# A change to a kernel

A Trainium2 kernel in raw Bass. Each change is traced through the code before it is run; then its result is given, and at the end why.

## The inputs

From the reference program:

~~~python
D_MODEL = 1024
BATCH = 1
SEQ = 256
DEPTH = 2
EPS = 1e-6
HEAD_DIM = 64
ATT_HEADS = 4
ATT_WIDTH = ATT_HEADS * HEAD_DIM
DILATED_PATTERNS = ((128, 1), (512, 4), (2048, 16))
ATT_BLOCK = 128
REL_BUCKETS = 32
REL_MAX_DISTANCE = 2048
GLA_HEADS = 4
GLA_DK = 64
GLA_DV = 128
GLA_RANK = 16
GLA_TAU = 16.0
GLA_CHUNK = 64
CONV_CH = 256
CONV_WIDTH = 3
MIX_WIDTH = ATT_WIDTH + GLA_HEADS * GLA_DV + CONV_CH
SPLIT_SIZES = (ATT_WIDTH, ATT_WIDTH, ATT_WIDTH,
               GLA_HEADS * GLA_DK, GLA_HEADS * GLA_DK,
               GLA_HEADS * GLA_DV, GLA_HEADS * GLA_DV,
               GLA_RANK,
               CONV_CH, CONV_CH, CONV_CH)
IN_COLS = 3 * ATT_WIDTH + 2 * GLA_HEADS * GLA_DK + 2 * GLA_HEADS * GLA_DV + GLA_RANK + 3 * CONV_CH
FFN_DENSE = 2816
N_EXPERTS = 8
TOP_K = 2
FFN_EXPERT = 3584
N_DENSE = (DEPTH + 1) // 2
N_MOE = DEPTH // 2
kernel_name = "hybrid_dilated_gla_shortconv_moe"
_drawn_inputs = setup_inputs
def setup_inputs(seed: int = 0) -> dict:
    key = jax.random.key(seed)
    ks = jax.random.split(key, 20)
    f32 = jnp.float32
    def nrm(k, shape, fan_in):
        return jax.random.normal(k, shape, f32) * fan_in ** -0.5
    def gain(k, shape):
        return 1.0 + 0.02 * jax.random.normal(k, shape, f32)
    return {
        "x": jax.random.normal(ks[0], (BATCH, SEQ, D_MODEL), f32),
        "w_mix_in": nrm(ks[1], (DEPTH, D_MODEL, IN_COLS), D_MODEL),
        "w_mix_out": nrm(ks[2], (DEPTH, MIX_WIDTH, D_MODEL), MIX_WIDTH),
        "g_mix": gain(ks[3], (DEPTH, D_MODEL)),
        "rel_bias": 0.2 * jax.random.normal(ks[4], (REL_BUCKETS, ATT_HEADS), f32),
        "gla_w_gate": nrm(ks[5], (DEPTH, GLA_RANK, GLA_HEADS * GLA_DK), GLA_RANK),
        "gla_b_gate": 0.1 * jax.random.normal(ks[6], (DEPTH, GLA_HEADS * GLA_DK), f32),
        "gla_g_norm": gain(ks[7], (DEPTH, GLA_DV)),
        "conv_w": nrm(ks[8], (DEPTH, CONV_WIDTH, CONV_CH), CONV_WIDTH),
        "g_ffn": gain(ks[9], (DEPTH, D_MODEL)),
        "ffn_w1": nrm(ks[10], (N_DENSE, D_MODEL, FFN_DENSE), D_MODEL),
        "ffn_w3": nrm(ks[11], (N_DENSE, D_MODEL, FFN_DENSE), D_MODEL),
        "ffn_w2": nrm(ks[12], (N_DENSE, FFN_DENSE, D_MODEL), FFN_DENSE),
        "moe_router": nrm(ks[13], (N_MOE, D_MODEL, N_EXPERTS), D_MODEL),
        "moe_w1": nrm(ks[14], (N_MOE, N_EXPERTS, D_MODEL, FFN_EXPERT), D_MODEL),
        "moe_w3": nrm(ks[15], (N_MOE, N_EXPERTS, D_MODEL, FFN_EXPERT), D_MODEL),
        "moe_w2": nrm(ks[16], (N_MOE, N_EXPERTS, FFN_EXPERT, D_MODEL), FFN_EXPERT),
        "g_final": gain(ks[17], (D_MODEL,)),
    }
def setup_inputs(seed=0):
    import zlib
    import numpy as np
    out = dict(_drawn_inputs(seed))
    spreads = {}
    factors = {}
    for name, (base, spread) in spreads.items():
        noise = np.random.default_rng([zlib.crc32(name.encode()), seed]).standard_normal(out[name].shape)
        drawn = base * np.exp(spread * noise) if base else spread * noise
        out[name] = __import__('jax').numpy.asarray(drawn.astype(out[name].dtype))
    for name, factor in factors.items():
        out[name] = (out[name] * factor).astype(out[name].dtype)
    return out
~~~

## The kernel

This version passes the check below. Parts that the changes do not touch are left out, as marked.

~~~python
from contextlib import ExitStack
import numpy as np
import concourse.bass as bass
from concourse import mybir
F32 = mybir.dt.float32
F32R = mybir.dt.float32r
I32 = mybir.dt.int32
U8 = mybir.dt.uint8
ALU = mybir.AluOpType
ACT = mybir.ActivationFunctionType
AX = mybir.AxisListType.X
ds = bass.ds
P = 128
D = 1024
SEQ = 256
NT = SEQ // P
KD = D // P
EPS = 1e-6
WARM = (0, 0, 6, 2)
DEPTH = 2
HD = 64
NH = 4
DV = 128
RANK = 16
CONV = 256
EXPERTS = 8
F_DENSE = 2816
F_EXPERT = 3584
FC = 512
BLOCK = 2048
LEVELS = 7
CAP = P
FAR = -1.0e30
DILATED_PATTERNS = ((128, 1), (512, 4), (2048, 16))
REL_BUCKETS = 32
REL_MAX_DISTANCE = 2048
C_AQ, C_AK, C_AV = 0, 256, 512
C_GQ, C_GK, C_GV, C_GR = 768, 1024, 1280, 1792
C_LR, C_IN, C_B, C_C = 2304, 2320, 2576, 2832
MIX_IN = [(C_AV, 256, 0, 8),
# ... lines 41 to 46 left out
OUT_ROWS = [0, 768, 256, 512]
N_IN = len(MIX_IN)
N_MIX = N_IN + len(OUT_ROWS)
DENSE_FULL = F_DENSE // FC
HALF = F_DENSE - DENSE_FULL * FC
N_DENSE_BLOCKS = 6 * DENSE_FULL + 3
BASE = [0, N_MIX + N_DENSE_BLOCKS]
DENSE0 = N_MIX
MOE0 = BASE[1] + N_MIX
CHUNKS = F_EXPERT // FC
PER_EXPERT = 6 * CHUNKS
SLOTS = 6
RAW_FIXED = 3
K_ID, K_LEV, K_IOTA, K_DOWN = 0, P, P + 9 * P, P + 10 * P
K_COLS = K_DOWN + 16
def block_size(n):
    m = n - BASE[1] if n >= BASE[1] else n
    if m < N_IN:
        return MIX_IN[m][1] * MIX_IN[m][3]
    return BLOCK
def raw_plan():
    slot, use, before, count, last = {}, {}, {}, [0] * SLOTS, [None] * SLOTS
    for n in range(MOE0 + 2 * PER_EXPERT):
        m = n - BASE[1] if n >= BASE[1] else n
        s = (m + 1) % RAW_FIXED if m < N_MIX else (m - N_MIX) % SLOTS
        slot[n], before[n] = s, last[s]
        count[s] += 1
        use[n], last[s] = count[s], n
    return slot, use, before
def shape_constants():
# ... lines 77 to 81 left out
        half = 1 << level
# ... lines 83 to 89 left out
    c[:, K_DOWN:K_DOWN + 16] = np.tile(np.arange(EXPERTS, 0, -1), 2)
# ... lines 91 to 101 left out
def trunk(nc, x_in, w_mix_in, w_mix_out, g_mix, rel_bias, gla_w_gate, gla_b_gate, gla_g_norm, conv_w,
# ... lines 103 to 106 left out
    with ctx:
        at = [(nc.sbuf_base + 31) // 32 * 32]
        def place(name, cols, dt=F32, offset=None):
            size = 1 if dt == U8 else 4
            where = at[0] if offset is None else offset
            t = nc.alloc_sbuf_tensor_at(name, [P, cols], dt, offset=where)
            if offset is None:
                at[0] += (cols * size + 31) // 32 * 32
            return t
# ... lines 116 to 118 left out
        x = place("x", NT * D)
        h_at = at[0]
        h = place("h", NT * D)
        f_at = at[0]
        f_hi = place("f_hi", KD * SEQ, F32R)
        f_lo = place("f_lo", KD * SEQ, F32R)
        consts = place("consts", K_COLS)
        masks = place("masks", LEVELS * P, U8)
        small = place("small", 224)
        router_hi = place("router_hi", 64, F32R)
        router_lo = place("router_lo", 64, F32R)
        arena = at[0]
        gv = place("gv", NT * NH * DV, offset=h_at)
        gr = place("gr", NT * NH * DV, offset=h_at + 4096)
        g_row = place("g_row", D)
        ffn_arena = at[0]
# ... lines 135 to 138 left out
        bias0 = place("bias0", NH * P)
# ... lines 140 to 145 left out
        log_a = place("log_a", 512)
        decay = place("decay", 512)
        scores = place("scores", 1024)
        cross = place("cross", 512)
        cin = place("cin", 512)
        cy = place("cy", 512)
        glr = place("glr", 256)
        w_gate = place("w_gate", 512)
        mix_end = at[0]
        base = {t: o for t, o in (("qT", ffn_arena), ("bias0", ffn_arena + 4 * 2048))}
        pT = place("pT", 1536, offset=base["qT"])
        qk_level = place("qk_level", 2048, offset=base["bias0"])
        go = place("go", 1024, offset=base["bias0"] + 4 * 2048)
        z_a = place("z_a", 512, offset=base["bias0"] + 4 * 2048 + 3 * 2048 + 4 * 2048)
        z_b = place("z_b", 512, offset=base["bias0"] + 4 * 2048 + 3 * 2048 + 5 * 2048)
        setup_hot = place("setup_hot", 512, offset=base["bias0"] + 4 * 2048)
        setup_rel = place("setup_rel", 8, offset=base["bias0"] + 5 * 2048)
        setup_wide = place("setup_wide", NH * P, offset=base["bias0"] + 6 * 2048)
        setup_bias = place("setup_bias", NH * 512, offset=base["bias0"] + 4 * 2048 + 3 * 2048)
        setup_masks = place("setup_masks", LEVELS * P, I32, offset=base["bias0"] + 4 * 2048 + 3 * 2048 + 4 * 2048)
        setup_router = place("setup_router", 64, offset=base["bias0"] + 5 * 2048 + 256)
        at[0] = ffn_arena
        raw += [place(f"raw{i}", BLOCK) for i in range(RAW_FIXED, SLOTS)]
        gate_out = [place(f"gate_out{i}", FC) for i in range(2)]
        gT_at = at[0]
        gT_hi = [place(f"gT_hi{i}", FC, F32R) for i in range(2)]
        gT_lo = [place(f"gT_lo{i}", FC, F32R) for i in range(2)]
# ... lines 173 to 202 left out
        bank = [ctx.enter_context(nc.psum_tensor(f"bank{i}", [P, 512], F32)) for i in range(8)]
        bias_dram = nc.dram_tensor("bias_by_distance", [P, NH * 512], F32).ap()
        def sem(name):
            return ctx.enter_context(nc.semaphore(name))
        raw_full = [sem(f"raw_full{i}") for i in range(SLOTS)]
        hi_ready, lo_ready, block_used = sem("hi_ready"), sem("lo_ready"), sem("block_used")
        x_loaded = [sem(f"x_loaded{t}") for t in range(NT)]
        consts_loaded, tables_loaded, params_loaded = sem("consts_loaded"), sem("tables_loaded"), sem("params_loaded")
        hot_loaded, first_gains, gains_loaded = sem("hot_loaded"), sem("first_gains"), sem("gains_loaded")
        gate_loaded = sem("gate_loaded")
        bias_ps, bias_sb, bias_stored, bias_loaded = (sem(n) for n in ("bias_ps", "bias_sb", "bias_stored", "bias_loaded"))
        ones_set, power_set, router_split = sem("ones_set"), sem("power_set"), sem("router_split")
        masks_set, c_ps = sem("masks_set"), sem("c_ps")
        x_ready, squares, means, roots, h_ready = (sem(n) for n in ("x_ready", "squares", "means", "roots", "h_ready"))
        hT_ps, hT_hi, hT_ready = sem("hT_ps"), sem("hT_hi"), sem("hT_ready")
        q_ps, glr_ps, gq_ps, z_ps = (sem(n) for n in ("q_ps", "glr_ps", "gq_ps", "z_ps"))
        qk_sb, glr_sb, cin_sb, gqk_sb, av_sb, ln_sb = (sem(n) for n in ("qk_sb", "glr_sb", "cin_sb", "gqk_sb", "av_sb", "ln_sb"))
        log_ready, e_ps, decay_sb, level_sb, s_ps, s_sb = (sem(n) for n in ("log_ready", "e_ps", "decay_sb", "level_sb", "s_ps", "s_sb"))
        att_ps, logits_sb, top_sb, exp_sb, prob_ready = (sem(n) for n in ("att_ps", "logits_sb", "top_sb", "exp_sb", "prob_ready"))
# ... lines 222 to 235 left out
        rel_set = sem("rel_set")
        act_step, dve_step = sem("act_step"), sem("dve_step")
        stored = sem("stored")
        def ident():
            return consts[:, K_ID:K_ID + P]
        def lev(i):
            return consts[:, K_LEV + i * P:K_LEV + (i + 1) * P]
        def quarter(f, j, t):
            return f[:, 4 * j * SEQ:4 * (j + 1) * SEQ].rearrange("p (k s) -> p k s", k=4)[:, :, t * P:(t + 1) * P]
        def four(b):
            return b[:].rearrange("p (k s) -> p k s", k=4)
        block = ctx.enter_context(nc.Block())
        def expert_block(t, k):
            return t * PER_EXPERT + (MOE0 + k)
        def turned(c):
            return 2 * (c % 2) if c < CHUNKS - 1 else 2
        def hidden(engine, c, t, i, turn):
            if t == 0:
                engine.wait_ge((h1_ps, h3_ps)[i], turn + (c + 1))
            else:
                per = 2 if c < DENSE_FULL else 1
                engine.wait_ge(block_used, 6 * turn + (DENSE0 + 6 * c + per * (i + 1)))
        @block.sync
        def _(sp):
            def fill(n, src, rows, cols, turn=0, per=0, uses=0):
                s = raw_slot[n]
                before = n - SLOTS if n >= MOE0 + 4 or per == PER_EXPERT else raw_before[n]
                dst = raw[s][:, 0:rows * cols].rearrange("p (k c) -> p k c", k=rows)
                until = None if before is None else sp.lower_val(per * turn + before + 1)
                load = sp.dma_start(dst, src)
                if until is not None:
                    load.wait_op(lo_ready, until, "sem-ge")
                load.then_inc(raw_full[s], 16)
            def ktiles(w):
                return w.rearrange("(k p) c -> p k c", p=P)
            def mixer(l):
                b = BASE[l]
                w = ktiles(w_mix_in[l])
                for i, (c, nc_, k, nk) in enumerate(MIX_IN):
                    if l == 0 and i == 3:
                        sp.dma_start(consts[:, P:], consts_in[:, P:]).then_inc(tables_loaded, 16)
                    fill(b + i, w[:, k:k + nk, c:c + nc_], nk, nc_)
                wo = w_mix_out[l]
                for i, r in enumerate(OUT_ROWS):
                    fill(b + N_IN + i, ktiles(wo[r:r + 2 * P, :]), 2, D)
            def dense_chunk(c, turn):
                n = DENSE0 + 6 * c
                cols = ds(turn * FC + c * FC, FC)
                for i, w in enumerate((ffn_w1, ffn_w3)):
                    for k in range(2):
                        if c == 0 and i == 1 and k == 1:
                            sp.wait_ge(mix_ready, 4)
                        fill(n + 2 * i + k, ktiles(w[0])[:, 4 * k:4 * k + 4, cols], 4, FC, turn, 6)
                for k in range(2):
                    rows = ffn_w2[0][ds(turn * FC + (c * FC + 2 * P * k), 2 * P), :]
                    fill(n + 4 + k, ktiles(rows), 2, D, turn, 6)
# ... lines 292 to 305 left out
            def fill_up(n, e, turn, t, c, i):
                for k in range(2):
                    src = (moe_w1, moe_w3)[i][0].rearrange("e (k p) c -> p e k c", p=P)
                    src = src[:, ds(turn + e, 1), 4 * k:4 * k + 4, c * FC:(c + 1) * FC]
                    fill(n + k, src.rearrange("p e k c -> p (e k) c"), 4, FC, t, PER_EXPERT)
            def fill_w2(n, e, turn, t, c, k):
                src = moe_w2[0].rearrange("e (k p) c -> p e k c", p=P)
                src = src[:, ds(turn + e, 1), 4 * c + 2 * k:4 * c + 2 * k + 2, :]
                fill(n, src.rearrange("p e k c -> p (e k) c"), 2, D, t, PER_EXPERT)
            def sweep_experts(sweep):
                if sweep:
                    for i in range(2):
                        fill_up(MOE0 + 2 * i, 0, 0, EXPERTS * sweep, 0, i)
                with sp.Fori(0, EXPERTS - 1) as e:
                    expert(sweep, 0, turn=e)
                expert(sweep, EXPERTS - 1, last=True)
# ... lines 322 to 345 left out
            sweep_experts(0)
            sp.wait_ge(count_sb, 1)
            count = sp.value_load(most_int[0:1, 0:1], min_val=0, max_val=SEQ)
            with sp.If(count > CAP):
                sweep_experts(1)
            for t in range(NT):
                sp.wait_ge(h_ready, 8 + t + 1)
                sp.dma_start(out[0, t * P:(t + 1) * P, :], h[:, t * D:(t + 1) * D]).then_inc(stored, 16)
            sp.wait_ge(stored, 16 * NT)
        @block.gpsimd
        def _(pool):
            def gains(row):
                pool.dma_start(g_row[:], bass.AP(tensor=row.tensor, offset=row.offset, ap=[[0, P], [1, D]])
                               ).then_inc(gains_loaded, 16)
            def gate_weights(l):
                g = w_gate[:, 0:256]
                pool.dma_start(g[0:RANK, :], gla_w_gate[l]).then_inc(gate_loaded, 16)
                pool.dma_start(g[RANK:RANK + 1, :], gla_b_gate[l:l + 1, :]).then_inc(gate_loaded, 16)
            def bias_tiles(l):
                for i, (tile_, n) in enumerate(((bias0, P), (bias1, 2 * P))):
                    src = bass.AP(tensor=bias_dram.tensor, offset=255 - P * i, ap=[[NH * 512 - 1, P], [512, NH], [1, n]])
                    pool.dma_start(tile_[:].rearrange("p (h s) -> p h s", h=NH), src).then_inc(bias_loaded, 16)
            def root(i):
                for t in range(NT):
                    pool.wait_ge(means, 2 * i + t + 1)
                    nc.gpsimd.tensor_tensor(rs[:, t:t + 1], ms[:, t:t + 1], power[:, 0:1], ALU.pow).then_inc(roots, 1)
            nc.gpsimd.memset(power, -0.5).then_inc(power_set, 1)
            pool.wait_ge(power_set, 1)
            pool.dma_start(setup_hot[0:REL_BUCKETS + 1, :], onehot_in).then_inc(hot_loaded, 16)
            pool.dma_start(setup_rel[0:REL_BUCKETS, 0:NH], rel_bias).then_inc(hot_loaded, 16)
            root(0)
            pool.dma_start(setup_masks[:], masks_in).then_inc(params_loaded, 16)
            pool.dma_start(conv_k, conv_w).then_inc(params_loaded, 16)
            pool.dma_start(gnorm, gla_g_norm).then_inc(params_loaded, 16)
            pool.dma_start(setup_router[:].rearrange("p (k e) -> p k e", k=KD),
                           moe_router[0].rearrange("(k p) e -> p k e", p=P)).then_inc(params_loaded, 16)
            pool.wait_ge(ones_set, 3)
            gate_weights(0)
            pool.wait_ge(bias_sb, NH)
            pool.dma_start(bias_dram, setup_bias[:]).then_inc(bias_stored, 16)
            pool.wait_ge(bias_stored, 16)
            bias_tiles(0)
            def head_roots(l):
                pool.wait_ge(ms8_sb, l + 1)
                nc.gpsimd.tensor_tensor(rs8, ms8, power, ALU.pow).then_inc(rs8_sb, 1)
            pool.wait_ge(power_set, 1)
            pool.wait_ge(h_ready, 2)
            gains(g_ffn[0])
            head_roots(0)
            root(1)
            pool.wait_ge(h_ready, 4)
            gains(g_mix[1])
            root(2)
            pool.wait_ge(x_ready, 4)
            pool.wait_ge(ones_set, 4)
            gate_weights(1)
            bias_tiles(1)
            pool.wait_ge(h_ready, 6)
            gains(g_ffn[1])
            head_roots(1)
            root(3)
            pool.wait_ge(h_ready, 8)
            gains(g_final)
            root(4)
        @block.scalar
        def _(act):
            def split(n, turn=0, per=0):
                s, w = raw_slot[n], n % SLOTS
                size = block_size(n)
                act.wait_ge(raw_full[s], 16 * (per // SLOTS) * turn + 16 * raw_use[n])
                if n >= SLOTS:
                    act.wait_ge(block_used, per * turn + n - SLOTS + 1)
                nc.scalar.copy(whi[w][:, 0:size], raw[s][:, 0:size]).then_inc(hi_ready, 1)
            def norm_squares(i, t):
                act.wait_ge(x_ready, 2 * (i - 1) + t + 1) if i else act.wait_ge(x_loaded[t], 16)
                nc.scalar.activation(h[:, t * D:(t + 1) * D], x[:, t * D:(t + 1) * D], ACT.Square,
                                     accum_out=sq[:, t:t + 1]).then_inc(squares, 1)
            def turn_hi(i, t):
                for j in range(2):
                    act.wait_ge(hT_ps, 4 * i + 2 * t + j + 1)
                    nc.scalar.copy(quarter(f_hi, j, t), four(bank[2 * t + j])).then_inc(hT_hi, 1)
            step = [0]
            def link(ins):
                step[0] += 1
                ins.then_inc(act_step, 1)
                act.wait_ge(act_step, step[0])
# ... lines 432 to 474 left out
                def level_decay(i):
                    act.wait_ge(e_ps, 8 * l + i + 1)
                    act.wait_ge(level_sb, 8 * l + i) if 8 * l + i else None
                    nc.scalar.activation(decay[:], bank[(4, 7)[i % 2]][:], ACT.Exp).then_inc(decay_sb, 1)
# ... lines 479 to 521 left out
            def d_silu(c, t, turn=0, width=FC):
                hidden(act, c, t, 0, turn)
                nc.scalar.activation(gate_out[t][:, 0:width], bank[2 * t][:, 0:width], ACT.Silu).then_inc(silu_sb, 1)
            def d_gT(c, t, turn=0, width=FC):
                act.wait_ge(gT_ps, 2 * turn + 2 * c + t + 1)
                nc.scalar.copy(gT_hi[t][:, 0:width], bank[2 * t][:, 0:width]).then_inc(gT_h, 1)
# ... lines 528 to 555 left out
            def e_silu_(c, t):
                act.wait_ge(block_used, expert_block(t, 6 * c if c else 2))
                nc.scalar.activation(gate_out[c % 2][:], bank[2 * (c % 2)][:], ACT.Silu).then_inc(e_silu, 1)
            def e_gT_hi_(c, u):
                act.wait_ge(e_gT_ps, u + c + 1)
                nc.scalar.copy(e_gT_hi[:], bank[turned(c)][:]).then_inc(e_gT_h, 1)
            def gathered(v):
                for j in range(2):
                    act.wait_ge(xe_ps, v + j + 1)
                    nc.scalar.copy(xe_hi[:, 512 * j:512 * (j + 1)], bank[6 + j][:]).then_inc(xe_h, 1)
            def pick_turned(v):
                act.wait_ge(pickT_ps, v + 1)
                nc.scalar.copy(pickT[:], bank[3][:, 0:NT * P]).then_inc(pickT_sb, 1)
# ... lines 569 to 571 left out
                def sp_(k):
                    split(MOE0 + k, t, PER_EXPERT)
# ... lines 574 to 651 left out
        def _(dve):
            step = [0]
            def link(ins):
                step[0] += 1
                ins.then_inc(dve_step, 1)
                dve.wait_ge(dve_step, step[0])
            def split(n, turn=0, per=0):
                s, w = raw_slot[n], n % SLOTS
                size = block_size(n)
                dve.wait_ge(hi_ready, per * turn + n + 1)
                nc.vector.tensor_tensor(wlo[w][:, 0:size], raw[s][:, 0:size], whi[w][:, 0:size].bitcast(F32),
                                        ALU.subtract).then_inc(lo_ready, 1)
            def rest(dst, src, hi, sem_in, value, sem_out):
                dve.wait_ge(sem_in, value)
                nc.vector.tensor_tensor(dst, src, hi.bitcast(F32), ALU.subtract).then_inc(sem_out, 1)
            def norm_row(i, t):
                dve.wait_ge(squares, 2 * i + t + 1)
                nc.vector.tensor_scalar(ms[:, t:t + 1], sq[:, t:t + 1], 1.0 / D, EPS, ALU.mult, ALU.add).then_inc(means, 1)
                dve.wait_ge(roots, 2 * i + t + 1)
                dve.wait_ge(gains_loaded, 16 * i) if i else dve.wait_ge(first_gains, 16)
                nc.vector.scalar_tensor_tensor(h[:, t * D:(t + 1) * D], x[:, t * D:(t + 1) * D], rs[:, t:t + 1],
                                               g_row[:], ALU.mult, ALU.mult).then_inc(h_ready, 1)
            def turn_lo(i, t):
                for j in range(2):
                    rest(quarter(f_lo, j, t), four(bank[2 * t + j]), quarter(f_hi, j, t),
                         hT_hi, 4 * i + 2 * t + j + 1, hT_ready)
            def norm(i, t):
                norm_row(i, t)
                turn_lo(i, t)
            def ones_row(l):
                nc.vector.memset(glr[0:32, :], 1.0).then_inc(ones_set, 1)
            def mixer(l):
                b = BASE[l]
                for k in range(6, 13):
                    split(b + k)
                dve.wait_ge(ln_sb, l + 1)
                dve.wait_ge(bias_stored, 16)
                link(nc.vector.scalar_tensor_tensor(log_a[:], bank[7][:], 0.0, z_a[:], ALU.min, ALU.subtract))
                nc.vector.tensor_scalar(log_a[:], log_a[:], 1.0 / 16.0, None, ALU.mult).then_inc(log_ready, 1)
                split(b + 13)
                split(b + 14)
                dve.wait_ge(bias_loaded, 32 * (l + 1))
                for t in range(NT):
                    n = P * (t + 1)
                    dst = (prob0, prob1)[t][:].rearrange("p (a o s) -> p a o s", a=2, o=2)
# ... lines 697 to 706 left out
                    nc.vector.tensor_scalar(neg[:, NH * t:NH * (t + 1)], top[:, NH * t:NH * (t + 1)], -1.0, None,
                                            ALU.mult).then_inc(top_sb, 1)
                for t in range(NT):
                    n = P * (t + 1)
# ... lines 711 to 718 left out
                def level_operands(i):
                    dve.wait_ge(decay_sb, 8 * l + i + 1)
                    if i >= 2:
                        dve.wait_ge(s_ps, 2 * (9 * l + i))
                    off = 1024 * (i % 2)
                    nc.vector.tensor_tensor(qk_level[:, off:off + 512], gqT[:], decay[:], ALU.mult)
                    nc.vector.tensor_tensor(qk_level[:, off + 512:off + 1024], gkT[:], decay[:],
                                            ALU.mult).then_inc(level_sb, 1)
                def level_scores(i):
                    for odd in range(2):
                        v = 18 * l + 2 * (i + 1) + odd + 1
                        dve.wait_ge(s_ps, v)
                        if i == LEVELS:
                            nc.vector.tensor_copy(cross[:, 256 * odd:256 * (odd + 1)],
                                                  bank[5 + odd][:, 0:256]).then_inc(s_sb, 1)
                            continue
                        dst = scores[:, 512 * odd:512 * (odd + 1)].rearrange("p (g t) -> p g t", g=4)
                        src = bank[5 + odd][:].rearrange("p (g t) -> p g t", g=4)
                        if i < 0:
                            one = ident().rearrange("p (g t) -> p g t", g=1).broadcast_to([P, 4, P])
                            nc.vector.tensor_tensor(dst, src, one, ALU.mult).then_inc(s_sb, 1)
                        else:
                            dve.wait_ge(s_sb, v - 2)
                            m = masks[:, i * P:(i + 1) * P].rearrange("p (g t) -> p g t", g=1).broadcast_to([P, 4, P])
                            nc.vector.copy_predicated(dst, m, src).then_inc(s_sb, 1)
                dve.wait_ge(gqk_sb, 2 * l + 2)
                level_operands(0)
                level_operands(1)
                dve.wait_ge(masks_set, 1)
                dve.wait_ge(consts_loaded, 16)
                dve.wait_ge(tables_loaded, 16)
                level_scores(-1)
                for i in range(LEVELS + 1):
                    level_scores(i)
                    if i + 2 <= LEVELS:
                        level_operands(i + 2)
                    if i == 0:
                        split(b + 15)
                        split(b + 16)
                    if i == 5:
                        dve.wait_ge(block_used, b + 13)
                        nc.vector.tensor_tensor(cy[:], cy[:], bank[1][:], ALU.mult).then_inc(conv_sb, 1)
                        rest(f_lo[:, 0:512], bank[0][:], f_hi[:, 0:512], mix_hi, 4 * l + 1, mix_ready)
                    if i == 7:
                        rest(f_lo[:, 512:1024], cy[:], f_hi[:, 512:1024], mix_hi, 4 * l + 2, mix_ready)
                    if i == 3:
                        dve.wait_ge(c_ps, l + 1)
                        dve.wait_ge(cin_sb, l + 1)
                        link(nc.vector.tensor_tensor(cin[:], cin[:], bank[2][:], ALU.mult))
# ... lines 768 to 783 left out
                dve.wait_ge(sq8_sb, l + 1)
                nc.vector.tensor_scalar(ms8, sq8, 1.0 / DV, EPS, ALU.mult, ALU.add).then_inc(ms8_sb, 1)
                dve.wait_ge(rs8_sb, l + 1)
                dve.wait_ge(gr_silu, l + 1)
# ... lines 788 to 813 left out
            def d_mult(c, t, turn=0, width=FC):
                u = 2 * c + t
                dve.wait_ge(silu_sb, 2 * turn + u + 1)
                hidden(dve, c, t, 1, turn)
                nc.vector.tensor_tensor(gate_out[t][:, 0:width], gate_out[t][:, 0:width], bank[2 * t + 1][:, 0:width],
                                        ALU.mult).then_inc(g_ready, 1)
            def d_gT(c, t, turn=0, width=FC):
                u = 2 * c + t
                rest(gT_lo[t][:, 0:width], bank[2 * t][:, 0:width], gT_hi[t][:, 0:width],
                     gT_h, 2 * turn + u + 1, gT_ready)
            def dense_chunk(c, turn=0):
# ... lines 825 to 836 left out
                else:
# ... lines 838 to 842 left out
                    for t in range(NT):
                        dve.wait_ge(y_ps, c + 1) if t == 0 else dve.wait_ge(block_used, BASE[1])
                        for j in range(2):
                            o = D * t + 512 * j
                            ins = nc.vector.tensor_tensor(x[:, o:o + 512], x[:, o:o + 512], bank[4 + 2 * t + j][:],
                                                          ALU.add)
                        ins.then_inc(x_ready, 1)
                        if t == 0:
                            norm_row(2, 0)
                    turn_lo(2, 0)
                    split(BASE[1] + 1)
                    norm_row(2, 1)
                    split(BASE[1] + 2)
                    turn_lo(2, 1)
                    split(BASE[1] + 3)
                    split(BASE[1] + 4)
                    split(BASE[1] + 5)
            def picks0():
                for t in range(NT):
                    nc.vector.tensor_scalar(pick[:, t * P:(t + 1) * P], consts[:, K_IOTA:K_IOTA + P],
                                            place1[:, EXPERTS * t:EXPERTS * t + 1], None,
                                            ALU.is_equal).then_inc(pick_sb, 1)
            def route():
# ... lines 866 to 868 left out
                for src, m, r, hot in ((logit, m1, r1, hot1), (second, m2, r2, hot2)):
# ... lines 870 to 881 left out
                    for t in range(NT):
                        o = EXPERTS * t
                        link(nc.vector.tensor_scalar(hot[:, o:o + EXPERTS], down, r[:, t:t + 1], None, ALU.is_equal))
                nc.vector.tensor_tensor(gdiff, m2, m1, ALU.subtract).then_inc(gdiff_sb, 1)
                nc.vector.tensor_tensor(chosen, hot1, hot2, ALU.add).then_inc(chosen_sb, 1)
                for t in range(NT):
# ... lines 888 to 910 left out
            def picks(sweep, e, v):
                dve.wait_ge(pickT_ps, v)
                where = (place1, place2)[sweep]
                for t in range(NT):
                    nc.vector.tensor_scalar(pick[:, t * P:(t + 1) * P], consts[:, K_IOTA:K_IOTA + P],
                                            where[:, ds(e + EXPERTS * t, 1)], None, ALU.is_equal).then_inc(pick_sb, 1)
            def gathered(v):
                for j in range(2):
                    rest(xe_lo[:, 512 * j:512 * (j + 1)], bank[6 + j][:], xe_hi[:, 512 * j:512 * (j + 1)],
                         xe_h, v + j + 1, xe_ready)
            def e_mult(c, u, t):
                dve.wait_ge(e_silu, u + c + 1)
                dve.wait_ge(block_used, expert_block(t, 6 * c + 2 if c else 4))
                nc.vector.tensor_tensor(gate_out[c % 2][:], gate_out[c % 2][:], bank[2 * (c % 2) + 1][:],
                                        ALU.mult).then_inc(e_g, 1)
            def e_gT_rest(c, u):
                rest(e_gT_lo[:], bank[turned(c)][:], e_gT_hi[:], e_gT_h, u + c + 1, e_gT)
# ... lines 928 to 930 left out
                def sp_(k):
                    split(MOE0 + k, t_, PER_EXPERT)
# ... lines 933 to 984 left out
                expert(sweep, EXPERTS - 1, last=True)
            nc.vector.memset(ones[:], 1.0).then_inc(ones_set, 1)
            nc.vector.memset(w_gate[0:32, :], 0.0).then_inc(ones_set, 1)
            ones_row(0)
            nc.vector.memset(setup_wide[REL_BUCKETS:REL_BUCKETS + 1, :], 1.0).then_inc(rel_set, 1)
            for t in range(NT):
                norm_row(0, t)
            dve.wait_ge(hot_loaded, 32)
            nc.vector.tensor_copy(setup_wide[0:REL_BUCKETS, :].rearrange("p (h m) -> p h m", h=NH),
                                  setup_rel[0:REL_BUCKETS, 0:NH].rearrange("p (h m) -> p h m", m=1)
                                  .broadcast_to([REL_BUCKETS, NH, P])).then_inc(rel_set, 1)
            turn_lo(0, 0)
            split(0)
            turn_lo(0, 1)
            split(1)
            split(2)
            for i in range(NH):
                dve.wait_ge(bias_ps, i + 1)
                nc.vector.tensor_copy(setup_bias[:, 512 * i:512 * (i + 1)],
                                      bank[(0, 1, 2, 7)[i]][:]).then_inc(bias_sb, 1)
            dve.wait_ge(router_split, 1)
            nc.vector.tensor_tensor(router_lo[:], setup_router[:], router_hi[:].bitcast(F32),
                                    ALU.subtract).then_inc(router_split, 1)
            for k in range(3, 6):
                split(k)
            dve.wait_ge(params_loaded, 64)
            nc.vector.tensor_copy(masks[:], setup_masks[:]).then_inc(masks_set, 1)
            mixer(0)
            dense_chunk(0)
# ... lines 1014 to 1026 left out
            count = dve.value_load(most_int[0:1, 0:1], min_val=0, max_val=SEQ)
            with dve.If(count > CAP):
                sweep_experts(1)
            for t in range(NT):
                nc.vector.tensor_copy(small2[:, 52 + t:53 + t], x[:, t * D:t * D + 1]).then_inc(x_ready, 1)
            for t in range(NT):
                norm_row(4, t)
        @block.tensor
        def _(pe):
            mm = nc.tensor.matmul
            def split3(dst, a_hi, a_lo, b_hi, b_lo, start, stop):
                mm(dst, a_hi, b_hi, start=start, stop=False)
                mm(dst, a_hi, b_lo, start=False, stop=False)
                return mm(dst, a_lo, b_hi, start=False, stop=stop)
            def weights(n, k, cols, c0, c1):
                w = n % SLOTS
                return (whi[w][:, k * cols + c0:k * cols + c1], wlo[w][:, k * cols + c0:k * cols + c1])
            def rows(k, t):
                o = k * SEQ + t * P
                return f_hi[:, o:o + P], f_lo[:, o:o + P]
            def feats(k):
                return f_hi[:, k * SEQ:(k + 1) * SEQ], f_lo[:, k * SEQ:(k + 1) * SEQ]
            def turn_rows(i, t):
                pe.wait_ge(h_ready, 2 * i + t + 1)
                for k in range(KD):
                    ins = pe.transpose(bank[2 * t + k // 4][:, k % 4 * P:(k % 4 + 1) * P],
                                       h[:, t * D + k * P:t * D + (k + 1) * P], ident())
                    if k % 4 == 3:
                        ins.then_inc(hT_ps, 1)
            def by_feature(blocks, cols, outs, free=True):
                ks = [(n, k) for n, nk in blocks for k in range(nk)]
                pe.wait_ge(lo_ready, blocks[-1][0] + 1)
                for i, (bk, at_, c, signal) in enumerate(outs):
                    for j, (n, k) in enumerate(ks):
                        w_hi, w_lo = weights(n, k, cols, c, c + P)
                        f_h, f_l = feats(j)
                        ins = split3(bank[bk][:, at_:at_ + SEQ], w_hi, w_lo, f_h, f_l, j == 0, j == len(ks) - 1)
                        if free and i == len(outs) - 1 and k == dict(blocks)[n] - 1:
                            ins.then_inc(block_used, 1)
                    if signal is not None:
                        ins.then_inc(signal, 1)
            def by_token(blocks, cols, t, bk, at_, signal):
                ks = [(n, k) for n, nk in blocks for k in range(nk)]
                pe.wait_ge(lo_ready, blocks[-1][0] + 1)
                for j, (n, k) in enumerate(ks):
                    w_hi, w_lo = weights(n, k, cols, 0, cols)
                    f_h, f_l = rows(j, t)
                    ins = split3(bank[bk][:, at_:at_ + cols], f_h, f_l, w_hi, w_lo, j == 0, j == len(ks) - 1)
                    if t == NT - 1 and k == dict(blocks)[n] - 1:
                        ins.then_inc(block_used, 1)
                if t == 0 and signal is not None:
                    ins.then_inc(signal, 1)
            def keep_warm(n):
                for _ in range(n):
                    mm(bank[6][:, 0:256], ident(), consts[:, 0:256], start=True, stop=True)
            def bias_by_distance():
                pe.wait_ge(hot_loaded, 32)
                pe.wait_ge(rel_set, 2)
                for i in range(NH):
                    mm(bank[(0, 1, 2, 7)[i]][:], setup_wide[0:REL_BUCKETS + 1, i * P:(i + 1) * P],
                       setup_hot[0:REL_BUCKETS + 1, :], start=True, stop=True).then_inc(bias_ps, 1)
            def head(i):
                return 64 * (i % 2), i // 2
            def mixer(l):
# ... lines 1091 to 1122 left out
                                 kT[off:off + HD, pr * SEQ:pr * SEQ + n], start=True, stop=True)
                        if pr == 1:
                            ins.then_inc(att_ps, 1)
                def decay_sums(i):
                    for pr in range(2):
                        for t in range(NT):
                            m = lev(i) if i < LEVELS else lev(LEVELS + t)
                            ins = mm(bank[(4, 7)[i % 2]][:, pr * SEQ + t * P:pr * SEQ + (t + 1) * P],
                                     log_a[:, t * 256 + pr * P:t * 256 + (pr + 1) * P], m, start=True, stop=True)
                    ins.then_inc(e_ps, 1)
                pe.wait_ge(log_ready, l + 1)
                pe.wait_ge(tables_loaded, 16)
                pe.wait_ge(gqk_sb, 2 * l + 2)
                decay_sums(0)
                decay_sums(1)
                pe.wait_ge(av_sb, l + 1)
                for t in range(NT):
                    by_token([(b + 9, 4), (b + 10, 4)], 512, t, 5 + t, 0, gv_ps)
# ... lines 1141 to 1189 left out
                    def values(s):
                        return av[:, s * 256 + i * HD:s * 256 + (i + 1) * HD]
# ... lines 1192 to 1214 left out
                        def inside(s):
                            a = 512 * odd + (pr * NT + s) * P
                            return scores[:, a:a + P]
# ... lines 1218 to 1253 left out
            def turn_gate(src, bk, width, ready, v, signal):
                pe.wait_ge(ready, v)
                for q in range(width // P):
                    ins = pe.transpose(bank[bk][:, q * P:(q + 1) * P], src[:, q * P:(q + 1) * P], ident())
                ins.then_inc(signal, 1)
# ... lines 1259 to 1274 left out
            def dense_up(c, t, i, turn=0):
                n = DENSE0 + 6 * c + 2 * i
                if c < DENSE_FULL:
                    blocks = [((n + k) % SLOTS, 4, 6 * turn + n + k + 1) for k in range(2)]
                    width = FC
                else:
                    n = DENSE0 + 6 * c + i
                    blocks = [(n % SLOTS, 8, n + 1)]
                    width = HALF
                up(2 * t + i, lambda j: rows(j, t), blocks, width, [], (h1_ps, h3_ps)[i] if t == 0 else None)
            def dense_turn(c, t, turn=0):
                turn_gate(gate_out[t], 2 * t, FC if c < DENSE_FULL else HALF, g_ready, 2 * turn + 2 * c + t + 1, gT_ps)
            def dense_down(c, t, turn=0):
                n = DENSE0 + 6 * c + 4
                if c < DENSE_FULL:
                    blocks = [((n + k) % SLOTS, 6 * turn + n + k + 1) for k in range(2)]
                else:
                    n = DENSE0 + 6 * c + 2
                    blocks = [(n % SLOTS, n + 1)]
                down(4 + 2 * t, gT_hi[t], gT_lo[t], blocks, c == 0, c == DENSE_FULL, gT_ready,
                     2 * turn + 2 * c + t + 1, y_ps if t == 0 else None)
# ... lines 1296 to 1312 left out
            def gather(v):
                pe.wait_ge(pick_sb, v * 2 + 2)
                for k in range(KD):
                    o = bank[6 + k // 4][:, (k % 4) * P:(k % 4 + 1) * P]
                    for t in range(NT):
                        a = t * D + k * P
                        mm(o, xn_hi[:, a:a + P], pick[:, t * P:(t + 1) * P], start=t == 0, stop=False)
                        ins = mm(o, xn_lo[:, a:a + P], pick[:, t * P:(t + 1) * P], start=False, stop=t == NT - 1)
                    if k % 4 == 3:
                        ins.then_inc(xe_ps, 1)
            def turn_pick():
                for t in range(NT):
                    ins = pe.transpose(bank[3][:, t * P:(t + 1) * P], pick[:, t * P:(t + 1) * P].bitcast(F32), ident())
                ins.then_inc(pickT_ps, 1)
            def expert(sweep, e, turn=0, last=False, first=False):
# ... lines 1328 to 1330 left out
                def places(k):
                    return xe_hi[:, k * P:(k + 1) * P], xe_lo[:, k * P:(k + 1) * P]
                def pair(k):
                    return [((MOE0 + k + i) % SLOTS, nb + (MOE0 + k + i + 1)) for i in range(2)]
                def e_up(c, i, k, ahead=0):
                    waits = []
                    if c == 0 and i == 0:
                        waits.append((xe_ready, (t_ + ahead) * 2 + 2))
                    if c == 1 and i == 1:
                        waits.append((pickT_sb, t_ + 1))
                    up(2 * (c % 2) + i, places, [(w, 4, v) for w, v in pair(k)], FC, waits, None)
                def e_turn(c):
                    turn_gate(gate_out[c % 2], turned(c), FC, e_g, u + c + 1, e_gT_ps)
                def e_down(c, k):
                    if c == 0:
                        pe.wait_ge(added, t_ + 1)
                    down(4, e_gT_hi, e_gT_lo, pair(k), c == 0, c == CHUNKS - 1, e_gT, u + c + 1, None)
# ... lines 1348 to 1365 left out
                for t in range(NT):
                    for j in range(2):
                        o = bank[(6, 4)[t] + j][:]
                        mm(o, pickT[:, t * P:(t + 1) * P], y_hi[:, 512 * j:512 * (j + 1)], start=True, stop=False)
                        mm(o, pickT[:, t * P:(t + 1) * P], y_lo[:, 512 * j:512 * (j + 1)], start=False,
                           stop=True).then_inc(back_ps, 1)
                if not last:
                    turn_pick()
            def sweep_experts(sweep):
                if sweep:
                    pe.wait_ge(added, EXPERTS * sweep + 1)
                gather(EXPERTS * sweep)
                turn_pick()
                expert(sweep, 0, first=True)
                with pe.Fori(0, EXPERTS - 1) as e:
                    expert(sweep, 0, turn=e)
                expert(sweep, EXPERTS - 1, last=True)
            pe.wait_ge(consts_loaded, 16)
            for t in range(NT):
                turn_rows(0, t)
# ... lines 1386 to 1404 left out
                                 router_lo[:, 8 * k:8 * k + 8], k == 0, k == KD - 1)
                if t == 0:
                    keep_warm(WARM[1])
            ins.then_inc(logit_ps, 1)
            keep_warm(WARM[2])
            pe.wait_ge(chosen_sb, 1)
            until = lev(LEVELS + 1)
            mm(bank[5][:, 0:8], until, chosen[:, 0:8], start=True, stop=True)
            mm(bank[5][:, 8:16], ones[:], chosen[:, 0:8], start=True, stop=False)
            mm(bank[5][:, 8:16], until, chosen[:, 8:16], start=False, stop=True)
            mm(bank[5][:, 16:24], ones[:], chosen[:, 0:8], start=True, stop=False)
            mm(bank[5][:, 16:24], ones[:], chosen[:, 8:16], start=False, stop=True).then_inc(place_ps, 1)
            keep_warm(WARM[3])
            pe.wait_ge(xn_ready, 2)
# ... lines 1419 to 1423 left out
_OUT_SHAPE = (1, SEQ, D)
def kernel(x, w_mix_in, w_mix_out, g_mix, rel_bias, gla_w_gate, gla_b_gate, gla_g_norm, conv_w, g_ffn,
# ... lines 1426 to 1438 left out
    for name, a in given.items():
        a = np.ascontiguousarray(a)
        arrays[f"in_{name}"] = a
        args.append(nc.dram_tensor(f"in_{name}", a.shape, mybir.dt.from_np(a.dtype), kind="ExternalInput").ap())
    args.append(nc.dram_tensor("out_0", _OUT_SHAPE, F32, kind="ExternalOutput").ap())
# ... lines 1444 to 1447 left out
~~~

## The check

Each version is built for the chip and then run in the instruction-level simulator with its race detector on. The run must end, and the outputs must be finite and agree with the reference within bounds. A version can fail by a data race, a semaphore race, a deadlock, NaN or inf, wrong values, a read of memory that it has not written, or a refusal by the build. The simulator fills memory that was never written with NaN and refuses most reads of bytes that still belong to an earlier tile.

## Change 1, to the kernel above

~~~diff
--- before.py
+++ after.py
@@ -57,8 +57,8 @@
 PER_EXPERT = 6 * CHUNKS
 SLOTS = 6
 RAW_FIXED = 3
-K_ID, K_LEV, K_IOTA, K_DOWN = 0, P, P + 9 * P, P + 10 * P
-K_COLS = K_DOWN + 16
+K_ID, K_IOTA, K_DOWN, K_LEV = 0, P, 2 * P, 2 * P + 16
+K_COLS = K_LEV + (LEVELS + 2) * P
 def block_size(n):
     m = n - BASE[1] if n >= BASE[1] else n
     if m < N_IN:
@@ -122,7 +122,8 @@
         f_at = at[0]
         f_hi = place("f_hi", KD * SEQ, F32R)
         f_lo = place("f_lo", KD * SEQ, F32R)
-        consts = place("consts", K_COLS)
+        consts = place("consts", K_LEV)
+        tables = place("tables", K_COLS - K_LEV, F32R)
         masks = place("masks", LEVELS * P, U8)
         small = place("small", 224)
         router_hi = place("router_hi", 64, F32R)
@@ -152,6 +153,8 @@
         glr = place("glr", 256)
         w_gate = place("w_gate", 512)
         mix_end = at[0]
+        log_hi = place("log_hi", 512, F32R, offset=ffn_arena + 4 * 8704)
+        log_lo = place("log_lo", 512, F32R, offset=ffn_arena + 4 * 6656)
         base = {t: o for t, o in (("qT", ffn_arena), ("bias0", ffn_arena + 4 * 2048))}
         pT = place("pT", 1536, offset=base["qT"])
         qk_level = place("qk_level", 2048, offset=base["bias0"])
@@ -163,6 +166,7 @@
         setup_wide = place("setup_wide", NH * P, offset=base["bias0"] + 6 * 2048)
         setup_bias = place("setup_bias", NH * 512, offset=base["bias0"] + 4 * 2048 + 3 * 2048)
         setup_masks = place("setup_masks", LEVELS * P, I32, offset=base["bias0"] + 4 * 2048 + 3 * 2048 + 4 * 2048)
+        setup_tables = place("setup_tables", K_COLS - K_LEV, offset=base["bias0"])
         setup_router = place("setup_router", 64, offset=base["bias0"] + 5 * 2048 + 256)
         at[0] = ffn_arena
         raw += [place(f"raw{i}", BLOCK) for i in range(RAW_FIXED, SLOTS)]
@@ -212,7 +216,7 @@
         gate_loaded = sem("gate_loaded")
         bias_ps, bias_sb, bias_stored, bias_loaded = (sem(n) for n in ("bias_ps", "bias_sb", "bias_stored", "bias_loaded"))
         ones_set, power_set, router_split = sem("ones_set"), sem("power_set"), sem("router_split")
-        masks_set, c_ps = sem("masks_set"), sem("c_ps")
+        masks_set, tables_set, c_ps = sem("masks_set"), sem("tables_set"), sem("c_ps")
         x_ready, squares, means, roots, h_ready = (sem(n) for n in ("x_ready", "squares", "means", "roots", "h_ready"))
         hT_ps, hT_hi, hT_ready = sem("hT_ps"), sem("hT_hi"), sem("hT_ready")
         q_ps, glr_ps, gq_ps, z_ps = (sem(n) for n in ("q_ps", "glr_ps", "gq_ps", "z_ps"))
@@ -239,7 +243,7 @@
         def ident():
             return consts[:, K_ID:K_ID + P]
         def lev(i):
-            return consts[:, K_LEV + i * P:K_LEV + (i + 1) * P]
+            return tables[:, i * P:(i + 1) * P]
         def quarter(f, j, t):
             return f[:, 4 * j * SEQ:4 * (j + 1) * SEQ].rearrange("p (k s) -> p k s", k=4)[:, :, t * P:(t + 1) * P]
         def four(b):
@@ -273,7 +277,8 @@
                 w = ktiles(w_mix_in[l])
                 for i, (c, nc_, k, nk) in enumerate(MIX_IN):
                     if l == 0 and i == 3:
-                        sp.dma_start(consts[:, P:], consts_in[:, P:]).then_inc(tables_loaded, 16)
+                        sp.dma_start(consts[:, P:], consts_in[:, P:K_LEV]).then_inc(consts_loaded, 16)
+                        sp.dma_start(setup_tables[:], consts_in[:, K_LEV:]).then_inc(tables_loaded, 16)
                     fill(b + i, w[:, k:k + nk, c:c + nc_], nk, nc_)
                 wo = w_mix_out[l]
                 for i, r in enumerate(OUT_ROWS):
@@ -384,6 +389,7 @@
             pool.wait_ge(bias_sb, NH)
             pool.dma_start(bias_dram, setup_bias[:]).then_inc(bias_stored, 16)
             pool.wait_ge(bias_stored, 16)
+            pool.wait_ge(tables_set, 1)
             bias_tiles(0)
             def head_roots(l):
                 pool.wait_ge(ms8_sb, l + 1)
@@ -664,9 +670,10 @@
             def rest(dst, src, hi, sem_in, value, sem_out):
                 dve.wait_ge(sem_in, value)
                 nc.vector.tensor_tensor(dst, src, hi.bitcast(F32), ALU.subtract).then_inc(sem_out, 1)
-            def norm_row(i, t):
+            def mean(i, t):
                 dve.wait_ge(squares, 2 * i + t + 1)
                 nc.vector.tensor_scalar(ms[:, t:t + 1], sq[:, t:t + 1], 1.0 / D, EPS, ALU.mult, ALU.add).then_inc(means, 1)
+            def norm_row(i, t):
                 dve.wait_ge(roots, 2 * i + t + 1)
                 dve.wait_ge(gains_loaded, 16 * i) if i else dve.wait_ge(first_gains, 16)
                 nc.vector.scalar_tensor_tensor(h[:, t * D:(t + 1) * D], x[:, t * D:(t + 1) * D], rs[:, t:t + 1],
@@ -676,6 +683,7 @@
                     rest(quarter(f_lo, j, t), four(bank[2 * t + j]), quarter(f_hi, j, t),
                          hT_hi, 4 * i + 2 * t + j + 1, hT_ready)
             def norm(i, t):
+                mean(i, t)
                 norm_row(i, t)
                 turn_lo(i, t)
             def ones_row(l):
@@ -687,7 +695,9 @@
                 dve.wait_ge(ln_sb, l + 1)
                 dve.wait_ge(bias_stored, 16)
                 link(nc.vector.scalar_tensor_tensor(log_a[:], bank[7][:], 0.0, z_a[:], ALU.min, ALU.subtract))
-                nc.vector.tensor_scalar(log_a[:], log_a[:], 1.0 / 16.0, None, ALU.mult).then_inc(log_ready, 1)
+                link(nc.vector.tensor_scalar(log_a[:], log_a[:], 1.0 / 16.0, None, ALU.mult))
+                link(nc.vector.tensor_copy(log_hi[:], log_a[:]))
+                nc.vector.tensor_tensor(log_lo[:], log_a[:], log_hi[:].bitcast(F32), ALU.subtract).then_inc(log_ready, 1)
                 split(b + 13)
                 split(b + 14)
                 dve.wait_ge(bias_loaded, 32 * (l + 1))
@@ -745,8 +755,7 @@
                 level_operands(0)
                 level_operands(1)
                 dve.wait_ge(masks_set, 1)
-                dve.wait_ge(consts_loaded, 16)
-                dve.wait_ge(tables_loaded, 16)
+                dve.wait_ge(consts_loaded, 32)
                 level_scores(-1)
                 for i in range(LEVELS + 1):
                     level_scores(i)
@@ -848,11 +857,13 @@
                                                           ALU.add)
                         ins.then_inc(x_ready, 1)
                         if t == 0:
+                            mean(2, 0)
                             norm_row(2, 0)
                     turn_lo(2, 0)
                     split(BASE[1] + 1)
+                    mean(2, 1)
+                    split(BASE[1] + 2)
                     norm_row(2, 1)
-                    split(BASE[1] + 2)
                     turn_lo(2, 1)
                     split(BASE[1] + 3)
                     split(BASE[1] + 4)
@@ -988,6 +999,7 @@
             ones_row(0)
             nc.vector.memset(setup_wide[REL_BUCKETS:REL_BUCKETS + 1, :], 1.0).then_inc(rel_set, 1)
             for t in range(NT):
+                mean(0, t)
                 norm_row(0, t)
             dve.wait_ge(hot_loaded, 32)
             nc.vector.tensor_copy(setup_wide[0:REL_BUCKETS, :].rearrange("p (h m) -> p h m", h=NH),
@@ -1002,6 +1014,8 @@
                 dve.wait_ge(bias_ps, i + 1)
                 nc.vector.tensor_copy(setup_bias[:, 512 * i:512 * (i + 1)],
                                       bank[(0, 1, 2, 7)[i]][:]).then_inc(bias_sb, 1)
+            dve.wait_ge(tables_loaded, 16)
+            nc.vector.tensor_copy(tables[:], setup_tables[:]).then_inc(tables_set, 1)
             dve.wait_ge(router_split, 1)
             nc.vector.tensor_tensor(router_lo[:], setup_router[:], router_hi[:].bitcast(F32),
                                     ALU.subtract).then_inc(router_split, 1)
@@ -1030,6 +1044,7 @@
             for t in range(NT):
                 nc.vector.tensor_copy(small2[:, 52 + t:53 + t], x[:, t * D:t * D + 1]).then_inc(x_ready, 1)
             for t in range(NT):
+                mean(4, t)
                 norm_row(4, t)
         @block.tensor
         def _(pe):
@@ -1126,12 +1141,14 @@
                 def decay_sums(i):
                     for pr in range(2):
                         for t in range(NT):
-                            m = lev(i) if i < LEVELS else lev(LEVELS + t)
-                            ins = mm(bank[(4, 7)[i % 2]][:, pr * SEQ + t * P:pr * SEQ + (t + 1) * P],
-                                     log_a[:, t * 256 + pr * P:t * 256 + (pr + 1) * P], m, start=True, stop=True)
+                            m = lev(i if i < LEVELS else LEVELS + t)
+                            o, a = pr * SEQ + t * P, t * 256 + pr * P
+                            for half, part in enumerate((log_hi, log_lo)):
+                                ins = mm(bank[(4, 7)[i % 2]][:, o:o + P], part[:, a:a + P], m,
+                                         start=half == 0, stop=half == 1)
                     ins.then_inc(e_ps, 1)
                 pe.wait_ge(log_ready, l + 1)
-                pe.wait_ge(tables_loaded, 16)
+                pe.wait_ge(tables_set, 1)
                 pe.wait_ge(gqk_sb, 2 * l + 2)
                 decay_sums(0)
                 decay_sums(1)
@@ -1408,7 +1425,7 @@
             ins.then_inc(logit_ps, 1)
             keep_warm(WARM[2])
             pe.wait_ge(chosen_sb, 1)
-            until = lev(LEVELS + 1)
+            until = lev(LEVELS + 1).bitcast(F32)
             mm(bank[5][:, 0:8], until, chosen[:, 0:8], start=True, stop=True)
             mm(bank[5][:, 8:16], ones[:], chosen[:, 0:8], start=True, stop=False)
             mm(bank[5][:, 8:16], until, chosen[:, 8:16], start=False, stop=True)
~~~

### Trace

1. The hunks in order.
 - `K_*`: the level tables move to the end of `consts_in`. IOTA is at 128, DOWN at 256, LEV at 272, and `K_COLS` is 1424.
 - `consts` shrinks to 272 columns, and `tables` (F32R, 1152 columns) is new.
 - `log_hi`, `log_lo` and `setup_tables` are overlays, and `tables_set` is a new semaphore.
 - `lev` reads `tables`.
 - SP: the one late table DMA becomes two, one counted on `consts_loaded` and one on `tables_loaded`.
 - Pool waits `tables_set` before `bias_tiles(0)`.
 - DVE: `mean` is split from `norm_row`. `log_a` is split into high and low parts. The `consts_loaded` wait goes from 16 to 32 and its `tables_loaded` wait goes. `split(BASE[1] + 2)` moves before `norm_row(2, 1)`. The tables are copied.
 - PE: `decay_sums` takes two matmuls per output, it waits `tables_set`, and `until` is bitcast.

2. Space and columns. `consts` was 128 + 1152 + 128 + 16 = 1424 columns. Now 272 + 1152 = 1424. 272 * 4 = 1088 bytes is a multiple of 32, so the sequential layout does not grow. The DMA `consts[:, P:]` from `consts_in[:, P:K_LEV]` moves 144 columns on both sides. `setup_tables` receives 1152 of 1152. `shape_constants` is partly left out. Its printed line uses `K_DOWN` by name, so that column follows the new layout.

3. Does `setup_tables` collide? It begins at `ffn_arena` column 2048 and ends at 3200. `setup_hot` begins at 2048 + 2048 = 4096, so these do not meet. `bias0` begins at the same place, and its first write is `bias_tiles(0)`, after `pool.wait_ge(tables_set, 1)`. The DVE copy that reads `setup_tables` waits `tables_loaded` 16, its only increment visible. Those two waits together close both sides. The copy needs only work already issued by SP, and Pool's new wait follows `bias_stored`. DVE reaches the copy after its four `bias_sb` increments without needing `bias_loaded`, so there is no cycle.

4. Where do `log_hi` and `log_lo` lie? `log_hi` covers columns 8704 to 9216 and `log_lo` 6656 to 7168. `z_a` begins at (8192 + 8192 + 6144 + 8192) / 4 = 7680 and `z_b` at 8192, ending at 8704. Neither meets the new pair. `setup_masks` ends at 7680 + 896 = 8576. `setup_bias` covers 5632 to 7680 and overlaps `log_lo`, but DVE waits `bias_stored` before any log write. The placements before `log_a` are partly left out. Sizes suggest that `log_a` is at 6656 and `cross` at 8704. Then `log_lo` is an in-place difference, each element read at its own address, in fp32 `tensor_tensor`, which the Trainium skill's VectorE page on perf modes keeps at 1x. `cross` is written at level 7 after its `s_ps`, and PE has by then read `log_hi` for the last level. The skill's PSUM page says that matmuls complete in program order, so this ordering holds.

5. Same-engine read after write on the log chain. The min/subtract, the scale and the copy to `log_hi` each go through `link`, which waits on `dve_step`. The last subtract signals `log_ready`. PE waits `log_ready` l + 1 before `decay_sums(0)`. The chain is ordered.

6. Matmul operands. `part` and `m` are both F32R, 128 by 128. First trip i=0: bank 4, o = 0, 128, 256, 384, each opened with start on the high part and closed with stop on the low part before the next opens. A middle trip i=3 uses bank 7; the last, i=7, uses bank 7 with `lev(7 + t)`. Could a new start clear a neighbour's bits? Each region's pair is finished by then, and data stay. `until` is F32 beside `chosen`, through the bitcast. Sums and types stand.

7. `mean` callers. `norm`, the dense tail, setup and the final pair each call `mean` before `norm_row`. `norm_row(0, t)` waits `roots` t + 1, raised by Pool after `means` t + 1. `mean(2, 1)` waits `squares` 6. The moved `split(BASE[1] + 2)` waits `hi_ready` from ACT. If ACT issued `turn_hi(2, 1)` ahead of that split, a cycle would form. ACT's order there is left out; DVE's old order put this split before `turn_lo(2, 1)`, which points to the harmless ACT order but does not prove it.

8. Waits on the constants. DVE needs IOTA and DOWN, and `dve.wait_ge(consts_loaded, 32)` is the sum of both DMAs, so that wait is exact. PE's `keep_warm` reads `consts[:, 0:256]`, whose upper half is now counted on `consts_loaded`, while PE itself waits only for 16. The calls with nonzero counts come after the mixer, where PE depends on DVE's scores produced after the wait for 32. That access is ordered through DVE.

9. The early wait: what can meet `pe.wait_ge(consts_loaded, 16)`? It precedes `turn_rows(0, t)`, which reads `ident()`, columns 0 to 127. The DMA that loads those columns is in lines left out. It must raise this semaphore by 16, since the old code waited for 16 here and loaded `consts[:, P:]` under `tables_loaded`. The new second DMA also raises `consts_loaded` by 16. Is it held until PE has passed? In `mixer(0)`, blocks 0, 1, 2 take raw slots 1, 2, 0, each with `before` None, so none of those fills waits. The second DMA is issued at i == 3, before `fill(b + 3)`, whose wait on `lo_ready` is attached to its own load and comes too late. Nothing printed makes the second DMA depend on PE or on the first DMA's completion.

10. Following it. Both can be in flight. The Trainium skill's DMA page says that a DMA's 16 increments arrive separately, that completion is not FIFO per issuing engine, and that two DMAs in flight on one semaphore can let a wait pass before the earlier has landed. With 15 increments of the identity load and 1 of the second, the count is 16 and PE transposes with part of the identity absent. Even if the data happen to arrive, the wait for 16 can be met by different increments. The old code kept the pair apart with two semaphores. The wait for 32 on DVE does not repair the earlier wait for 16 on PE.

11. Weighing. The log chain and operands close on printed lines; the overlays and PE's late reads of `consts` lean partly on lines left out. The moved split stays a small doubt. The shared `consts_loaded` is met first, at PE's opening wait, and exists on every run as an unordered pair of increments. The forecast is a semaphore race there. The residual doubt is a wait in the left-out SP lines ahead of `mixer(0)`.

Verdict before the run: it fails with a semaphore race (chance of passing: 14 in 100).

### Result

The version failed with a semaphore race.

~~~text
SemaphoreRace: PE (I-3992) waits for semaphore $111 consts_loaded >= 16, which can be met by SP (I-137) (incremented it to 16) and also by SP (I-141) (incremented it to 32): on hardware the wait may pass after either.
~~~

## Trying a fix

Steps 9 and 10 found this: PE's `consts_loaded` >= 16 is the opening wait, I-141 (to 32) the new `consts[:, P:]` load, I-137 likely the left-out identity load. A repair must count I-141 elsewhere; `tables_loaded`, waited only at its full 32, needs no new semaphore.

~~~diff
--- before.py
+++ after.py
@@ -278,5 +278,5 @@
                 for i, (c, nc_, k, nk) in enumerate(MIX_IN):
                     if l == 0 and i == 3:
-                        sp.dma_start(consts[:, P:], consts_in[:, P:K_LEV]).then_inc(consts_loaded, 16)
+                        sp.dma_start(consts[:, P:], consts_in[:, P:K_LEV]).then_inc(tables_loaded, 16)
                         sp.dma_start(setup_tables[:], consts_in[:, K_LEV:]).then_inc(tables_loaded, 16)
                     fill(b + i, w[:, k:k + nk, c:c + nc_], nk, nc_)
@@ -756,5 +756,5 @@
                 level_operands(1)
                 dve.wait_ge(masks_set, 1)
-                dve.wait_ge(consts_loaded, 32)
+                dve.wait_ge(consts_loaded, 16)
                 level_scores(-1)
                 for i in range(LEVELS + 1):
@@ -1015,5 +1015,5 @@
                 nc.vector.tensor_copy(setup_bias[:, 512 * i:512 * (i + 1)],
                                       bank[(0, 1, 2, 7)[i]][:]).then_inc(bias_sb, 1)
-            dve.wait_ge(tables_loaded, 16)
+            dve.wait_ge(tables_loaded, 32)
             nc.vector.tensor_copy(tables[:], setup_tables[:]).then_inc(tables_set, 1)
             dve.wait_ge(router_split, 1)
~~~

`consts_loaded` then rises only to 16, and both late loads must land before DVE passes `tables_loaded` 32, ahead of the table copy and of every printed use of IOTA or DOWN. PE's later `keep_warm` is ordered through DVE. A left-out wait on `tables_loaded` would spoil the sum, and the moved `split(BASE[1] + 2)` or the log overlays may hide a second fault. The printed lines speak for a pass. Chance of passing: 85 in 100.

The patched version passed the check.

The pass confirms that I-141's increment was the fault, in the simulator; the patched version was not run on a chip. The patch cures it: the shared `tables_loaded` is waited on only at its full 32 in printed lines. It gives up independence, as the table copy, and through `tables_set` Pool and PE, now also wait for the IOTA and DOWN load. An SP wait on `consts_loaded` 16 before that load was another place, since the second increment would then come after the ones that PE's wait counts. So the statement before the patch that a repair must count I-141 elsewhere was too strong. The identity load and the absence of other waits were guessed at left-out lines.

## Why change 1 failed

The deciding rule comes from the message: a wait that either of two unordered increments can meet is refused. Before the change the second load counted on `tables_loaded`, which kept it away from PE's opening wait.

A chip can be harmed. The Trainium skill's DMA page says that each SDMA engine posts its own +1, so part of the identity can be missing when the wait passes. That order is not run.

The trace in hindsight. The forecast was right. Steps 9 and 10 decided it, and both hold. Recounted: `K_COLS` is 272 + 1152 = 1424, `setup_tables` spans columns 2048 to 3200, `z_a` begins at 7680, blocks 0, 1, 2 take slots 1, 2, 0, and `mean(2, 1)` waits for 6.

Step 9 inferred the left-out identity load, and the message supports it. Step 4 guessed where `log_a` and `cross` lie, step 7 guessed ACT's order, and step 8 leaned on partly left-out PE code. The patched version keeps the overlays and the moved split and passed, so those doubts are settled for the simulator only.

To carry over. When a change makes a second DMA count on an existing semaphore, check every earlier wait on it, not just the one raised to the new total: some line must hold the second DMA back until the lower wait has passed or the first DMA has landed, or the second DMA must count on its own semaphore or on one that is waited on only for its full total.
